# A change to a kernel

A Trainium2 kernel in raw Bass. Each change is traced through the code before it is run; then its result is given, and at the end why.

## The inputs

From the reference program:

~~~python
D_MODEL = 1024
BATCH = 1
SEQ = 256
DEPTH = 2
N_A_LAYERS = DEPTH // 2
N_B_LAYERS = DEPTH - N_A_LAYERS
D_FF = 2816
A_HEADS = 8
A_KEY_DIM = 128
A_VAL_DIM = D_MODEL // A_HEADS
A_FORGET_DIM = A_HEADS * A_KEY_DIM
A_VAL_WIDTH = A_HEADS * A_VAL_DIM
A_IN_WIDTH = 2 * A_FORGET_DIM + 2 * A_VAL_WIDTH
A_CHUNK = 64
B_WINDOWS = (128, 512, 2048)
B_DILATIONS = (1, 4, 16)
B_GROUPS = 3
B_HEADS = 16
B_HEAD_DIM = D_MODEL // B_HEADS
B_QKV_WIDTH = B_GROUPS * B_HEADS * B_HEAD_DIM
B_BLOCK = 128
NUM_BUCKETS = 32
MAX_DISTANCE = 2048
EPS = 1e-6
N_A_LAYERS_2 = DEPTH // 2
N_B_LAYERS_2 = DEPTH - N_A_LAYERS_2
HEAD_DIM = 64
SB_HEADS = D_MODEL // HEAD_DIM
SWA_Q_HEADS = D_MODEL // HEAD_DIM
SWA_KV_HEADS = 4
SWA_GROUP = SWA_Q_HEADS // SWA_KV_HEADS
WINDOW = 128
Q_BLOCK = 128
ROPE_THETA = 10000.0
RMS_EPS = 1e-6
FFN_RES_SCALE = 0.5
_drawn_inputs = setup_inputs
def setup_inputs(seed=0):
    out = dict(first_inputs(seed))
    for name, value in second_inputs(seed + 1).items():
        if name != "x":
            out[name + "_2"] = value
    return out
def setup_inputs(seed=0):
    import zlib
    import numpy as np
    out = dict(_drawn_inputs(seed))
    spreads = {}
    factors = {'k_gain': 3.381,
     'b_q_gain': 3.607,
     'ffn1_norm_2': 6.31,
     'mix_norm_2': 4.928,
     'ffn2_norm_2': 7.312,
     'kv_norm_2': 8.0,
     'swa_sinks_2': 166.074,
     'final_norm_2': 23.987}
    for name, (base, spread) in spreads.items():
        noise = np.random.default_rng([zlib.crc32(name.encode()), seed]).standard_normal(out[name].shape)
        drawn = base * np.exp(spread * noise) if base else spread * noise
        out[name] = __import__('jax').numpy.asarray(drawn.astype(out[name].dtype))
    for name, factor in factors.items():
        out[name] = (out[name] * factor).astype(out[name].dtype)
    return out
~~~

## The kernel

This version passes the check below. Parts that the changes do not touch are left out, as marked.

~~~python
# ... lines 1 to 3 stand in the diff
from concourse import mybir
ALU = mybir.AluOpType
ACT = mybir.ActivationFunctionType
AX = mybir.AxisListType
F32 = mybir.dt.float32
F32R = mybir.dt.float32r
I32 = mybir.dt.int32
P = 128
T = 256
# ... lines 13 to 15 left out
FC = FF // P
FPAIRS = FC // 2
W2 = 2 * P
NPAIR = KC // 2
# ... lines 20 to 25 stand in the diff
GROUPS = 3
WINDOWS = (128, 512, 2048)
DILATIONS = (1, 4, 16)
BUCKETS = 32
# ... lines 30 to 32 left out
A_HEADS = 8
# ... lines 34 to 37 left out
HALVES = {
    "k8": ((0, 4 * W2, 4), (4 * W2, 4 * W2, 4)),
    "k11": ((0, 6 * W2, 6), (6 * W2, 5 * W2, 5)),
}
SLOT = FC // 2 * W2
HALF = 6 * W2
def t5_bucket(dist):
    exact = BUCKETS // 2
    large = exact + (np.log(np.maximum(dist, 1) / exact) / np.log(MAX_DISTANCE / exact) * (BUCKETS - exact)).astype(np.int32)
    return np.where(dist < exact, dist, np.minimum(large, BUCKETS - 1)).astype(np.int32)
CONST_WIDTHS = [
    ("ident", P), ("ones", P), ("blk64", P), ("neg_suffix", P), ("neg_ones", P), ("rot", P), ("dup0", P), ("dup1", P),
# ... lines 50 to 57 left out
def constants():
# ... lines 59 to 64 left out
    put("ones", np.ones((P, P)))
    put("blk64", (i[:, None] // HD == i[None, :] // HD).astype(np.float32))
    put("neg_suffix", -(i[:, None] >= i[None, :]).astype(np.float32))
    put("neg_ones", -np.ones((P, P)))
# ... lines 69 to 100 left out
def build_program(nc, io, upto=None):
# ... lines 102 to 104 left out
    def sem(name):
        return ctx.enter_context(nc.semaphore(name))
# ... lines 107 to 158 left out
    LAST = len(updates) - 1
# ... lines 160 to 194 left out
    lb = sb("lb", [P, A_HEADS])
    oml = sb("oml", [P, A_HEADS])
# ... lines 197 to 204 left out
    r_col = sb("r_col", [P, P])
# ... lines 206 to 214 left out
    ident, ones = const("ident"), const("ones")
# ... lines 216 to 236 left out
    ps = ctx.enter_context(nc.psum_tensor("ps", [P, 8, 2 * T], F32))
# ... lines 238 to 248 left out
    slot_done = sem("slot_done")
    first_half_done = sem("first_half_done")
    evac_done = sem("evac_done")
# ... lines 252 to 277 left out
    r_col_ready = sem("r_col_ready")
# ... lines 279 to 308 left out
    def bank_of(fill):
        return ps[:, fill % 2, :]
# ... lines 311 to 324 left out
    before = dict(zip(order[1:], order))
# ... lines 326 to 329 left out
    hg_raw = [sb(f"hg_raw{n}", [P, 2 * T], F32, region) for n in range(2)]
    hg_exp = [sb(f"hg_exp{n}", [P, 2 * T], F32, region) for n in range(3)]
# ... lines 332 to 335 left out
    hg_g = sb("hg_g", [P, 2 * T], F32, region)
    hg_v = sb("hg_v", [P, 2, T // P, 2 * P], F32, region)
    hg_E = sb("hg_E", [P, 2, LEVELS, T], F32, region)
    hg_P = sb("hg_P", [P, 2, T], F32, region)
    hg_Pc = sb("hg_Pc", [P, 2, P], F32, region)
# ... lines 341 to 345 left out
    hg_osq = sq[:, 0:T]
    hg_mask_in, hg_zero = sem("hg_mask_in"), sem("hg_zero")
    hg_e = sem("hg_e")
    hg_d = sem("hg_d")
# ... lines 350 to 356 stand in the diff
    hg_on, hg_og, hg_ohi = sem("hg_on"), sem("hg_og"), sem("hg_ohi")
    HG_UNITS = A_HEADS // 2
    HG_QFI = 3 * HG_UNITS
    HG_SLOTS = HG_QFI + HG_UNITS
    HG_TICKS = HG_SLOTS + NPAIR
    HG_SCORES = 3
# ... lines 363 to 366 left out
    HG_GATE = tuple(max(HG_QFI + u + 1, HG_START[2 * u + 1] + 5) for u in range(HG_UNITS))
    def hg_heads(t, offset):
        return [hd for hd in range(A_HEADS) if HG_START[hd] + offset == t]
    def hg_units(t, offset):
        return [u for u in range(HG_UNITS) if HG_GATE[u] + offset == t]
    def hg_split(t):
# ... lines 373 to 378 stand in the diff
        return slice(T * (hd % 2), T * (hd % 2 + 1))
    def hg_half(ap, level, second):
        b = 1 << level
        return ap.rearrange("p (n b) -> p n b", b=2 * b)[:, :, b * second:b * second + b]
    hg_all = ps[:, HG_SCORES:HG_SCORES + 3, :].rearrange("p b n -> p (b n)")
    HG_OWN = (LEVELS - 1) * P
    HG_CROSS = HG_OWN + T
# ... lines 386 to 407 left out
        sem(n) for n in ("dl_scored", "dl_biased", "dl_neg", "dl_exp", "dl_rd", "dl_sc0", "dl_sc1")]
# ... lines 409 to 439 left out
    def dl_rows(a, g):
        odd = (a + (g == SWAPPED)) % 2
        return slice(HD * odd, HD * (odd + 1))
# ... lines 443 to 475 left out
        sem(n) for n in ("kv_rot", "kv_cos", "kv_sin", "kv_sum", "kv_dup", "kv_dupd")]
# ... lines 477 to 491 left out
        sem(n) for n in ("sw_rot", "sw_cos", "sw_sin", "sw_qr", "sw_scored", "sw_masked", "sw_neg", "sw_dm", "sw_exp", "sw_snk")]
    sw_dn, sw_rd, sw_sc0, sw_sc1, sw_turned, sw_PTd, sw_pv, sw_ohi, sw_zero = [
        sem(n) for n in ("sw_dn", "sw_rd", "sw_sc0", "sw_sc1", "sw_turned", "sw_PTd", "sw_pv", "sw_ohi", "sw_zero")]
# ... lines 495 to 500 left out
        S = sw_S[:, u % 2, :]
# ... lines 502 to 585 left out
    def _(pe):
        pe.sem_inc(slot_done, 2)
        pe.sem_inc(first_half_done, 2)
        def products(n, n2, par, kind, hi, lo, fill, bank, wait_x=None, mid=None):
            pe.wait_ge(evac_done, fill + 1)
# ... lines 591 to 608 left out
            mm.then_inc(slot_done, 1)
        def value_products(n, n2, par, kind, hi, lo, fill, bank, mid=None):
            pe.wait_ge(evac_done, fill + 1)
# ... lines 612 to 627 left out
            mm.then_inc(slot_done, 1)
        def wide_products(n, n2, par, kind, moving, fill, bank, waits, first=True, last=True, chunk0=0, mid=None):
            if first:
                pe.wait_ge(evac_done, fill + 1)
# ... lines 632 to 649 left out
            mm.then_inc(slot_done, 1)
        def sum_squares(e):
            pe.wait_ge(acc_done, NPAIR * (e + 1))
            nc.tensor.matmul(ps[:, BANK_SUM, 0:T], ones, acc[:, 0:T], start=True, stop=False)
            nc.tensor.matmul(ps[:, BANK_SUM, 0:T], ones, acc[:, T:2 * T], start=False, stop=True).then_inc(ss_ready, 1)
# ... lines 655 to 673 left out
        def out_slot(name, m, oT, o_base, mid):
# ... lines 675 to 681 left out
            if m == 0:
                pe.wait_ge(evac_done, st["fill"] + 2)
# ... lines 684 to 702 left out
            mm.then_inc(slot_done, 1)
        def hgrn():
# ... lines 705 to 708 left out
            def late(t):
                for hd in hg_heads(t, 5):
# ... lines 711 to 715 left out
                    nc.tensor.matmul(hg_sums(hd), ones, hg_osq[:, :], start=True, stop=True).then_inc(hg_oss, 1)
                for hd in hg_heads(t, 4):
                    par, col = hd // 2 % 2, slice(P * (hd % 2), P * (hd % 2 + 1))
                    pe.wait_ge(hg_sm, LEVELS * (hd + 1))
                    pe.wait_ge(hg_Pcr, hd + 1)
# ... lines 721 to 772 left out
        def dil():
            st, e, ek = stages["dil"], reads["dil"], reads["dil"] - 1
            def steps(point):
# ... lines 776 to 785 left out
                for two in dl_due(point, DL_PV):
                    u, c = divmod(two, 2)
                    pe.wait_ge(dl_PTd, 2 * two + 2)
                    pe.wait_ge(evac_done, st["fill"] + DL_UNIT * u + DL_UNIT - 1 + 3)
# ... lines 790 to 847 left out
        def stick():
# ... lines 849 to 860 left out
            def late(t):
                for u in sk_scores_at(t):
                    pe.wait_ge(evac_done, st["fill"] + 2 * u + 1 + 3)
# ... lines 864 to 878 left out
                for u in sk_values_at(t):
                    pe.wait_ge(sk_wr, u + 1)
                    pe.wait_ge(evac_done, st["fill"] + SK_QK + u + 3)
# ... lines 882 to 906 left out
        def swa_kv():
# ... lines 908 to 914 left out
            pe.wait_ge(evac_done, st["fill"] + 3)
# ... lines 916 to 921 left out
        def swa():
            st, e = stages["swa"], reads["swa"]
            def early(t):
                for u in sw_at(t, 1):
                    pe.wait_ge(evac_done, st["fill"] + u + 3)
# ... lines 927 to 968 left out
            pe.wait_ge(evac_done, stages["swa_kv"]["fill"] + 1 + 3)
# ... lines 970 to 1010 left out
        for t in range(T // P):
            for c in range(2):
                mm = nc.tensor.matmul(ps[:, BANK_LAST, t:t + 1], acc[:, T * c + P * t:T * c + P * (t + 1)], ones[:, 0:1],
# ... lines 1014 to 1016 left out
    def _(act):
# ... lines 1018 to 1022 left out
        def split_high(n, n2, par, kind, halves=(0, 1)):
# ... lines 1024 to 1026 left out
            for half in halves:
                off, size, _ = HALVES[kind][half]
                act.wait_ge(slot_done if half or wider else first_half_done, n + 1)
                act.wait_ge(w_arrived[2 * par + half], 16 * n2 + 16)
                nc.scalar.activation(whi[:, par, off:off + size], raw[:, 2 * par + half, :size], ACT.Copy).then_inc(hi_done, 1)
        def high_x(e, m, fill):
            act.wait_ge(evac_done, fill + 3)
            for which, col in updates[e][1]:
                for c in range(2 * m, 2 * m + 2):
                    nc.scalar.activation(operand[which][0][:, c, :], x[:, c, :], ACT.Copy,
                                         scale=gains[:, col + c:col + c + 1]).then_inc(xhi_done, 1)
            for c in range(2 * m, 2 * m + 2) if e == LAST else ():
                col = GAIN["final_norm_2"] + c
                nc.scalar.activation(fin[:, c, :], x[:, c, :], ACT.Copy, scale=gains[:, col:col + 1]).then_inc(final_y, 1)
# ... lines 1041 to 1043 left out
        def norm(e, cols=T):
            act.wait_ge(ms_ready, e + 1)
            nc.scalar.activation(ms_ln[:, 0:cols], ms[:, 0:cols], ACT.Ln).then_inc(ms_ln_done, 1)
            act.wait_ge(ms_ln_done, e + 1)
            nc.scalar.activation(r0[:, 0:cols], ms_ln[:, 0:cols], ACT.Exp, scale=-0.5).then_inc(r0_ready, 1)
# ... lines 1049 to 1051 left out
        def ffn(f):
            st = stages[f"up{f}"]
            def body(i):
# ... lines 1055 to 1057 left out
                act.wait_ge(slot_done, at(st, i, 0)[0] + 3)
                act.wait_ge(gr_done, p + 1)
                nc.scalar.activation(pair(gate[:, :]), wide(UP_BANKS[0], 0), ACT.Copy).then_inc(gate_copied, 1)
# ... lines 1061 to 1064 left out
                nc.scalar.activation(gate_e[:, :], gate[:, :], ACT.Exp, scale=-1.0).then_inc(gate_exp, 1)
                split_high(*ahead_of(st, i, 1), (0,))
                act.wait_ge(gate_den, p + 1)
                nc.scalar.activation(gate_e[:, :], gate_e[:, :], ACT.Ln).then_inc(gate_ln, 1)
                act.wait_ge(gate_ln, p + 1)
                nc.scalar.activation(gate_s[:, :], gate_e[:, :], ACT.Exp, scale=-1.0).then_inc(sig_ready, 1)
                act.wait_ge(slot_done, at(st, i, 1)[0] + 3)
                act.wait_ge(hT_ready, p + 1)
                nc.scalar.activation(pair(h[:, :]), wide(UP_BANKS[1], 0), ACT.Copy).then_inc(h_copied, 1)
                split_high(*ahead_of(st, i, 1), (1,))
                act.wait_ge(h_made, p + 1)
                nc.scalar.activation(hidden(i, 0), pair(h[:, :]), ACT.Copy).then_inc(hhi_done, 1)
# ... lines 1077 to 1084 left out
            st = stages[name]
            for pair_of in range(NPAIR) if m == NPAIR - 1 else ():
                high_x(update_of[name], pair_of, st["fill"] + pair_of)
            split_high(*ahead_of(st, m // 2, m % 2))
# ... lines 1089 to 1098 stand in the diff
                for hd in hg_heads(t, 1):
                    act.wait_ge(hg_dif, hd + 1)
                    nc.scalar.activation(hg_E[:, hd % 2, :, :], hg_E[:, hd % 2, :, :], ACT.Exp).then_inc(hg_dec, 1)
            def late(t):
                for hd in hg_heads(t, 5):
# ... lines 1104 to 1106 left out
                    nc.scalar.activation(hg_rms[:, :], hg_sums(hd), ACT.Ln, scale=1.0 / P, bias=eps[:, :]).then_inc(hg_oln, 1)
                    act.wait_ge(hg_oln, hd + 1)
                    nc.scalar.activation(hg_rms[:, :], hg_rms[:, :], ACT.Exp, scale=-0.5).then_inc(hg_or, 1)
                for u in hg_split(t):
                    act.wait_ge(hg_og, u + 1)
                    nc.scalar.activation(hg_oT[0][:, 2 * u:2 * u + 2, :], hg_out[:, 2 * u:2 * u + 2, :], ACT.Copy).then_inc(hg_ohi, 1)
                for hd in hg_heads(t, 4):
                    act.wait_ge(hg_o, hd + 1)
                    nc.scalar.activation(hg_out[:, hd, :], ps[:, HG_OUT, 0:T], ACT.Copy).then_inc(hg_oc, 1)
# ... lines 1116 to 1121 left out
            for t in range(HG_TICKS):
# ... lines 1123 to 1125 left out
                    act.wait_ge(bias_copied, 1)
                if 0 < t <= BIAS_STORES:
                    store_bias((t - 1) // 4, (t - 1) % 4)
                if t < HG_SLOTS:
# ... lines 1130 to 1147 stand in the diff
                            act.wait_ge(hg_ckd, 2 * u)
# ... lines 1149 to 1158 stand in the diff
                    if j == 0:
                        sigmoid_end(3 * u + 1, hg_exp[0][:, :])
                    if j == 1:
                        sigmoid_end(3 * u + 2, hg_exp[1][:, :])
                        if u == 0:
                            act.wait_ge(lb_ready, 7)
                            nc.scalar.activation(ln_oml[:, :], lbt[:, 3, :], ACT.Ln).then_inc(hg_ln, 1)
# ... lines 1166 to 1185 stand in the diff
            def load_bias(hd):
                src = bass.AP(bias_dram.tensor, hd * P * ROW + P - 1, [[ROW - 1, P], [HEADS * P * ROW, GROUPS], [1, T]])
                act.dma_start(dl_bias[:, hd % 2, :, :], src).then_inc((dl_bias_in0, dl_bias_in1)[hd % 2], 16)
            def steps(point):
                slot = dl_projected(point)
                if slot is not None and not dl_slot(slot)[2]:
# ... lines 1192 to 1195 left out
                    nc.scalar.activation(dl_rr[:, :], ps[:, BANK_SUM, :], ACT.Ln, scale=1.0 / HD, bias=eps[:, :]).then_inc(dl_ln, 1)
                    act.wait_ge(dl_ln, n + 1)
                    nc.scalar.activation(dl_rr[:, :], dl_rr[:, :], ACT.Exp, scale=-0.5).then_inc(dl_rrd, 1)
                for two in dl_due(point, DL_PV):
                    u, c = divmod(two, 2)
                    if c == 1:
                        act.wait_ge(dl_pv, two + 1)
                        nc.scalar.activation(flat(dl_oT[0][:, 2 * u:2 * u + 2, :]), ps[:, DL_OUT, :], ACT.Copy).then_inc(dl_ohi, 1)
                for hd in dl_due(point, DL_TURN):
# ... lines 1205 to 1207 left out
                    nc.scalar.activation(dl_PT[:, hd % 2, :], dl_ps, ACT.Copy).then_inc(dl_PTd, 1)
                for hd in dl_due(point, DL_SCORES):
                    act.wait_ge(dl_neg, hd + 1)
                    S = dl_S[:, hd % 2, :]
                    for tile, keys in ((1, T), (0, P)):
                        ex = nc.scalar.activation(dl_blocks(S, keys), dl_blocks(S, keys), ACT.Exp, bias=dl_nmax[:, hd % 2, tile:tile + 1],
# ... lines 1214 to 1217 left out
            def squared(t):
                n = dl_qk_number(t)
                act.wait_ge(evac_done, st["fill"] + t + 3)
# ... lines 1221 to 1228 left out
            for t in range(DL_TICKS):
                steps(2 * t)
                if t < DL_SLOTS:
                    n = st["base"] + t
                    split_high(n + 2, (n + 2) // 2, n % 2, kinds[n + 2], (0,))
                    if t == 0:
                        stage_norm("dil")
                        nc.scalar.activation(dl_blk[:, :], const("blk64"), ACT.Copy).then_inc(dl_blkr, 1)
# ... lines 1237 to 1242 left out
        def stick():
# ... lines 1244 to 1248 left out
            def late(t):
                for u in sk_scores_at(t):
# ... lines 1251 to 1255 left out
                    nc.scalar.activation(sk_e[:, :], sk_e[:, :], ACT.Exp, scale=-1.0).then_inc(sk_ex, 1)
                    act.wait_ge(sk_ex, u + 1)
                    nc.scalar.activation(sk_e[:, :], sk_e[:, :], ACT.Ln, bias=1.0).then_inc(sk_ln, 1)
                for u in sk_values_at(t):
                    act.wait_ge(sk_pv, u + 1)
                    nc.scalar.activation(flat(sk_oT[0][:, 2 * u:2 * u + 2, :]), ps[:, SK_OUT, :], ACT.Copy).then_inc(sk_ohi, 1)
            for t in range(SK_TICKS):
                n = st["base"] + t
                early(t)
                if t < SK_SLOTS:
                    if t == 0:
                        split_high(*ahead_of(st, 0, 0), (0,))
                        stage_norm("stick")
                        for tile, name in ((sk_mask, "neg_mask"), (sk_ident, "ident")):
                            nc.scalar.activation(tile[:, :], const(name), ACT.Copy).then_inc(sk_const, 1)
# ... lines 1271 to 1274 left out
        def swa_kv():
# ... lines 1276 to 1286 left out
            nc.scalar.activation(flat(kdup[:, :, :]), ps[:, KV_DUP:KV_DUP + 2, :].rearrange("p b n -> p (b n)"), ACT.Copy).then_inc(kv_dupd, 1)
        def swa():
            st = stages["swa"]
            def early(t):
                for u in sw_at(t, 3):
# ... lines 1292 to 1294 left out
                    nc.scalar.activation(sw_PT[:, :], sw_turn, ACT.Copy).then_inc(sw_PTd, 1)
            def late(t):
                for u in sw_at(t, 3):
                    act.wait_ge(sw_pv, u + 1)
                    nc.scalar.activation(flat(sw_oT[0][:, 2 * u:2 * u + 2, :]), ps[:, SW_OUT, :], ACT.Copy).then_inc(sw_ohi, 1)
                for u in sw_at(t, 1):
                    act.wait_ge(sw_neg, u + 1)
                    for a in range(4):
                        for tile in range(2):
                            S = sw_biased(u, a, tile)
                            nc.scalar.activation(S, S, ACT.Exp, bias=sw_nmax[:, u % 2, tile, a:a + 1],
# ... lines 1306 to 1359 left out
        nc.scalar.activation(out_sb[:, 0, :], ps[:, OUT_TURNED[0]:OUT_TURNED[0] + 2, :].rearrange("p b n -> p (b n)"), ACT.Copy,
                             scale=r[:, LAST % 2, 0:1]).then_inc(final_copied[0], 1)
    @block.vector
    def _(dve):
        dve.sem_inc(lo_done, 4)
        dve.sem_inc(evac_done, 2)
# ... lines 1366 to 1373 left out
        def update_x(e, m, source, scale):
            if e == 0:
                op = nc.vector.tensor_copy(xpair(m), source)
            else:
                op = nc.vector.scalar_tensor_tensor(xpair(m), source, scale, xpair(m), ALU.mult, ALU.add)
            op.then_inc(evac_done, 1)
# ... lines 1380 to 1388 left out
        def norm(e, between=None, cols=T, bank=BANK_SUM):
            dve.wait_ge(ss_ready, e + 1)
            nc.vector.tensor_scalar(ms[:, 0:cols], ps[:, bank, 0:cols], 1.0 / D, EPS, ALU.mult, ALU.add).then_inc(ms_ready, 1)
# ... lines 1392 to 1394 left out
            nc.vector.scalar_tensor_tensor(newton[:, 0, 0:cols], r0[:, 0:cols], -0.5, r0[:, 0:cols], ALU.mult, ALU.mult).then_inc(newton_a, 1)
            dve.wait_ge(newton_a, e + 1)
            nc.vector.tensor_tensor(newton[:, 1, 0:cols], newton[:, 0, 0:cols], ms[:, 0:cols], ALU.mult).then_inc(newton_b, 1)
            dve.wait_ge(newton_b, e + 1)
            nc.vector.scalar_tensor_tensor(r[:, e % 2, 0:cols], newton[:, 1, 0:cols], 1.5, r0[:, 0:cols], ALU.add, ALU.mult).then_inc(r_ready, 1)
# ... lines 1400 to 1405 left out
        def scaled(out, fill, e, factor=None):
            if factor is None:
                op = nc.vector.tensor_tensor(pair(out), pair(bank_of(fill)), r_of(e), ALU.mult)
            else:
                op = nc.vector.scalar_tensor_tensor(pair(out), pair(bank_of(fill)), factor, r_of(e), ALU.mult, ALU.mult)
            op.then_inc(evac_done, 1)
        def norm_columns(nth, e):
            dve.wait_ge(r_ready, e + 1)
            for tt in range(T // P):
                if tt or nth:
                    dve.wait_ge(r_col_ready, T // P * nth + tt)
                nc.vector.tensor_tensor_reduce(r_diag[:, :], r[:, e % 2, P * tt:P * (tt + 1)], ident, 1.0, 0.0, ALU.mult, ALU.max,
                                               r_col[:, tt:tt + 1]).then_inc(r_col_ready, 1)
            dve.wait_ge(r_col_ready, T // P * (nth + 1))
        def scaled_values(out, fill):
            for tt in range(T // P):
                op = nc.vector.tensor_scalar(out[:, tt, :], bank_of(fill)[:, W2 * tt:W2 * (tt + 1)], r_col[:, tt:tt + 1], None, ALU.mult)
            op.then_inc(evac_done, 1)
        def ffn(f):
            st, e = stages[f"up{f}"], reads[f"up{f}"]
            def body(i):
# ... lines 1427 to 1430 left out
                nc.vector.tensor_tensor(pair(gate[:, :]), wide(UP_BANKS[0], 1), pair(gate[:, :]), ALU.add).then_inc(evac_done, 1)
# ... lines 1432 to 1434 left out
                dve.wait_ge(evac_done, st["fill"] + 2 * i + 3)
# ... lines 1436 to 1439 left out
                nc.vector.tensor_scalar(gate_e[:, :], gate_e[:, :], EXP_MAX, 1.0, ALU.min, ALU.add).then_inc(gate_den, 1)
                split_low(*ahead_of(st, i, 1), (0,))
                dve.wait_ge(h_copied, p + 1)
                nc.vector.tensor_tensor(pair(h[:, :]), wide(UP_BANKS[1], 1), pair(h[:, :]), ALU.add).then_inc(evac_done, 1)
                dve.wait_ge(gs_done, p + 1)
                dve.wait_ge(evac_done, st["fill"] + 2 * i + 4)
# ... lines 1446 to 1449 left out
            for m in range(NPAIR):
                split_low(*ahead_of(st, m, 0))
                dve.wait_ge(slot_done, at(st, m, 1)[0] + 3)
                nc.vector.scalar_tensor_tensor(pair(xpair(m)), wide(DOWN_BANKS[m % 2], 1), 0.5, pair(xpair(m)), ALU.mult, ALU.add).then_inc(half_added, 1)
                dve.wait_ge(half_added, NPAIR * f + m + 1)
                nc.vector.scalar_tensor_tensor(pair(xpair(m)), wide(DOWN_BANKS[m % 2], 0), 0.5, pair(xpair(m)), ALU.mult, ALU.add).then_inc(evac_done, 1)
# ... lines 1456 to 1458 left out
        def out_slot(name, m):
            st, e = stages[name], update_of[name]
            for pair_of in range(NPAIR) if m == NPAIR - 1 else ():
                if pair_of < NPAIR - 1:
                    dve.wait_ge(out_ready, out_before(name) + pair_of + 1)
                else:
                    dve.wait_ge(slot_done, st["base"] + m + 3)
                update_x(e, pair_of, ps[:, OUT_BANKS[name][pair_of], :], 1.0)
                if pair_of > 1:
                    low_x(e, pair_of - 2)
            if m == NPAIR - 1:
                low_x(e, m - 1)
                low_x(e, m)
# ... lines 1472 to 1480 stand in the diff
                    dve.wait_ge(hg_dec, hd + 1)
                    dve.wait_ge(hg_qs, hd // 2 + 1)
                    for level in range(LEVELS):
                        op = nc.vector.tensor_tensor(hg_half(hg_E[:, hd % 2, level, :], level, 1), hg_half(hg_E[:, hd % 2, level, :], level, 1),
# ... lines 1485 to 1491 left out
            def late(t):
                if t != HG_GATE[-1]:
                    split_outputs(t)
                for hd in hg_heads(t, 3):
# ... lines 1496 to 1498 left out
                    dve.wait_ge(hg_S, hd + 1)
                    if hd > 1:
                        dve.wait_ge(hg_o, hd - 1)
                    for level in range(LEVELS - 1):
                        b = 1 << level
                        if level:
# ... lines 1505 to 1511 stand in the diff
                                              hg_all[:, HG_OWN:HG_OWN + T].rearrange("p (a t) -> p a t", a=2)).then_inc(hg_sm, 1)
                if t != HG_START[0] + 2:
                    queries(t)
                for hd in hg_heads(t, 5):
# ... lines 1516 to 1526 left out
            for t in range(HG_TICKS):
                if t < HG_SLOTS:
                    u, j = hg_slot(t)
                    n = st["base"] + t
                    if t == 1:
                        dve.wait_ge(lb_exp, 1)
                        nc.vector.tensor_tensor(lbt[:, 2, :], lbt[:, 0, :], lbt[:, 1, :], ALU.add).then_inc(lb_ready, 1)
                        dve.wait_ge(lb_ready, 2)
                        nc.vector.reciprocal(lbt[:, 3, :], lbt[:, 2, :]).then_inc(lb_ready, 1)
                        dve.wait_ge(lb_ready, 3)
                        nc.vector.tensor_tensor(lbt[:, 2, :], lbt[:, 0, :], lbt[:, 3, :], ALU.mult).then_inc(lb_ready, 1)
                        nc.vector.tensor_tensor(oml[:, :], lbt[:, 1, :], lbt[:, 3, :], ALU.mult).then_inc(lb_ready, 1)
                        dve.wait_ge(lb_ready, 5)
# ... lines 1540 to 1551 stand in the diff
                        if v:
                            dve.wait_ge(hg_dif, 2 * v)
                        for a in range(2):
                            cols = slice(T * a, T * (a + 1))
                            nc.vector.tensor_tensor_scan(hg_c[:, cols], ones[:, 0:1].broadcast_to([P, T]),
                                                         hg_exp[1][:, cols], 0.0, ALU.mult, ALU.add).then_inc(hg_cum, 1)
                        for a in range(2):
                            hd, cols = 2 * v + a, slice(T * a, T * (a + 1))
                            dve.wait_ge(hg_l, 3 * v + 3)
# ... lines 1561 to 1589 stand in the diff
                        nc.vector.tensor_copy(aux[:, :], ps[:, HG_VBANK, P:P + AUX]).then_inc(aux_ready, 1)
                        dve.wait_ge(aux_ready, 1)
                        l0, l1 = aux[:, 0:A_HEADS], aux[:, A_HEADS:2 * A_HEADS]
                        nc.vector.tensor_tensor(lbt[:, 2, :], l0, l1, ALU.max).then_inc(lb_ready, 1)
# ... lines 1594 to 1602 left out
        def dil():
            st, e, ek = stages["dil"], reads["dil"], reads["dil"] - 1
            def steps(point):
# ... lines 1606 to 1633 left out
                for hd in dl_due(point, DL_SCORES):
# ... lines 1635 to 1639 left out
                    for tile, keys in ((1, T), (0, P)):
                        nc.vector.tensor_tensor_reduce(dl_blocks(S, keys), dl_scores(keys), dl_bias[:, hd % 2, :, T - keys:T],
                                                       1.0, -3.0e38, ALU.add, ALU.max, dl_max[:, hd % 2, tile:tile + 1]).then_inc(dl_biased, 1)
# ... lines 1643 to 1648 left out
            for t in range(DL_TICKS):
                steps(2 * t)
                if t < DL_SLOTS:
                    n = st["base"] + t
                    u, j, values = dl_slot(t)
                    dve.wait_ge(slot_done, n + 3)
                    if values:
                        if u > 1:
                            dve.wait_ge(dl_pv, 2 * (u - 1))
                        scaled_values(dl_v[:, u % 2, j - 2 * GROUPS, :, :], st["fill"] + t)
                    else:
# ... lines 1660 to 1662 left out
                        scaled(dl_t[:, t % 2, :], st["fill"] + t, ek if j % 2 else e)
# ... lines 1664 to 1674 left out
        def stick():
            st, e = stages["stick"], reads["stick"]
            def late(t):
                for u in sk_scores_at(t):
# ... lines 1679 to 1681 left out
                    nc.vector.scalar_tensor_tensor(sk_sp[:, :], sk_all, 0.0, sk_e[:, :], ALU.max, ALU.add).then_inc(sk_spd, 1)
# ... lines 1683 to 1689 left out
            for t in range(SK_TICKS):
# ... lines 1691 to 1695 left out
                dve.wait_ge(slot_done, n + 3)
                if t < SK_QK:
# ... lines 1698 to 1700 left out
                    if t % 2 == 0:
                        for odd in range(2):
                            rows = slice(HD * odd, HD * (odd + 1))
                            op = nc.vector.scalar_tensor_tensor(pair(sk_q[rows, u % 2, odd, :]), pair(bank_of(st["fill"] + t)[rows, :]), HD ** -0.5,
                                                                r_of(e)[rows, :, :], ALU.mult, ALU.mult)
                        op.then_inc(evac_done, 1)
                    else:
                        scaled(sk_k[:, u % 2, :], st["fill"] + t, e)
                else:
# ... lines 1710 to 1712 left out
                    scaled_values(sk_v[:, u % 2, :, :], st["fill"] + t)
                split_low(n + 2, (n + 2) // 2, n % 2, kinds[n + 2], (0, 1) if t else (1,))
                late(t)
        def swa_kv():
# ... lines 1717 to 1719 left out
            for j in range(2):
                dve.wait_ge(slot_done, st["base"] + j + 3)
# ... lines 1722 to 1732 left out
            nc.vector.tensor_tensor(kv_c[:, :], kv_c[:, :], kv_s[:, :], ALU.add).then_inc(kv_sum, 1)
            split_low(*ahead_of(st, 0, 1))
        def swa():
            st, e = stages["swa"], reads["swa"]
            def early(t):
                for u in sw_at(t, 1):
# ... lines 1739 to 1746 left out
                    for odd in range(2):
                        rows = slice(HD * odd, HD * (odd + 1))
                        op = nc.vector.tensor_tensor(sw_q[rows, u % 2, odd, :], sw_c[rows, u % 2, :], sw_s[rows, :], ALU.add)
                    op.then_inc(sw_qr, 1)
            def late(t):
# ... lines 1752 to 1755 left out
                for u in sw_at(t, 1):
# ... lines 1757 to 1759 left out
                    for a in range(4):
                        for tile in range(2):
                            keys = T if tile else P
                            nc.vector.tensor_tensor_reduce(sw_biased(u, a, tile), sw_scores(a, tile), swa_mask[:, T - keys:T], 1.0,
                                                           sinks[:, 4 * u + a:4 * u + a + 1], ALU.add, ALU.max,
# ... lines 1765 to 1768 left out
                    nc.vector.tensor_tensor(sw_sink[:, u % 2, :, :], sw_nmax[:, u % 2, :, :],
                                            sinks[:, 4 * u:4 * u + 4].unsqueeze(1).broadcast_to([P, 2, 4]), ALU.add).then_inc(sw_dm, 1)
            def last(t):
                for u in sw_at(t, 2):
                    dve.wait_ge(sw_snk, u + 1)
                    dve.wait_ge(sw_exp, 8 * u + 8)
                    nc.vector.tensor_tensor(sw_den[:, u % 2, :, :], sw_sum[:, u % 2, :, :], sw_sink[:, u % 2, :, :], ALU.add).then_inc(sw_dn, 1)
# ... lines 1776 to 1782 left out
            for t in range(SW_TICKS):
                early(t)
                last(t)
                if t < SW_UNITS:
                    dve.wait_ge(slot_done, st["base"] + t + 3)
# ... lines 1788 to 1790 left out
                    scaled(sw_t[:, t % 2, :], st["fill"] + t, e, HD ** -0.5)
# ... lines 1792 to 1827 left out
        norm(LAST, cols=T // P, bank=BANK_LAST)
# ... lines 1829 to 1833 left out
    def _(pool):
        pool.sem_inc(gr_done, 1)
        pool.sem_inc(hT_ready, 1)
        def squares(e, m, fill):
            pool.wait_ge(evac_done, fill + 3)
# ... lines 1839 to 1842 left out
            elif m == NPAIR - 1:
                pool.wait_ge(acc_done, NPAIR * e + m)
                pool.wait_ge(sq_last_done, e + 1)
                nc.gpsimd.tensor_tensor(acc[:, :], acc[:, :], sq_last[:, :], ALU.add).then_inc(acc_done, 1)
            else:
# ... lines 1848 to 1850 left out
                nc.gpsimd.tensor_tensor(acc[:, :], acc[:, :], sq[:, :], ALU.add).then_inc(acc_done, 1)
# ... lines 1852 to 1868 left out
        def hgrn():
            nc.gpsimd.memset(hg_P[:, :, :], 0.0).then_inc(hg_zero, 1)
            for t in range(HG_TICKS):
                for u in range(HG_UNITS):
                    if t == HG_QFI + u + 1:
# ... lines 1874 to 1880 stand in the diff
                    if u > 1:
                        pool.wait_ge(hg_S, 2 * u - 2)
                    nc.gpsimd.tensor_tensor(hg_q[:, u % 2, :], hg_raw[0][:, :], hg_exp[0][:, :], ALU.mult).then_inc(hg_qs, 1)
                for hd in hg_heads(t, 4):
# ... lines 1885 to 1888 left out
                for hd in hg_heads(t, 0):
                    c, ck = hg_c[:, hg_cols(hd)], hg_ck[:, hg_cols(hd)]
                    pool.wait_ge(hg_ckd, hd + 1)
                    if hd > 1:
                        pool.wait_ge(hg_S, hd - 1)
# ... lines 1894 to 1900 left out
                for u in hg_units(t, 0):
                    pool.wait_ge(hg_on, 2 * u + 2)
                    pool.wait_ge(hg_gs, u + 1)
                    out = flat(hg_out[:, 2 * u:2 * u + 2, :])
                    nc.gpsimd.tensor_tensor(out, out, hg_g[:, :], ALU.mult).then_inc(hg_og, 1)
# ... lines 1906 to 1917 left out
        def swa_kv():
            st = stages["swa_kv"]
            pool.wait_ge(evac_done, st["fill"] + 3)
            pool.wait_ge(kv_rope_in, 32)
            nc.gpsimd.tensor_tensor(pair(kv_c[:, :]), pair(kv_t[:, :]), rope_of(0), ALU.mult).then_inc(kv_cos, 1)
        def swa():
            st = stages["swa"]
            nc.gpsimd.memset(sw_q[:, :, :, :], 0.0).then_inc(sw_zero, 1)
            for u in range(SW_UNITS + 1):
                if u < SW_UNITS:
                    pool.wait_ge(evac_done, st["fill"] + u + 3)
# ... lines 1929 to 1964 left out
def kernel(**inputs):
    import concourse.bacc as bacc
    from concourse.bass_utils import run_bass_kernel_spmd
# ... lines 1968 to 1977 left out
~~~

## The check

Each version is built for the chip and then run in the instruction-level simulator with its race detector on. The run must end, and the outputs must be finite and agree with the reference within bounds. A version can fail by a data race, a semaphore race, a deadlock, NaN or inf, wrong values, a read of memory that it has not written, or a refusal by the build. The simulator fills memory that was never written with NaN and refuses most reads of bytes that still belong to an earlier tile.

## Change 1, to the kernel above

~~~diff
--- before.py
+++ after.py
@@ -1,3 +1,4 @@
+import math
 from contextlib import ExitStack
 import numpy as np
 import concourse.bass as bass
@@ -20,6 +21,7 @@
 EPS = 1e-6
 EXP_MAX = 2.0 ** 60
 GATE_MIN = 2.0 ** -60
+GATE_MAX_IN = 60.0 * math.log(2.0)
 NEG = -1e30
 HEADS = 16
 HD = 64
@@ -350,7 +352,7 @@
     hg_l = sem("hg_l")
     hg_s = sem("hg_s")
     hg_qs, hg_gs = sem("hg_qs"), sem("hg_gs")
-    hg_f, hg_ln, hg_lf, hg_cum, hg_ckd = [sem(n) for n in ("hg_f", "hg_ln", "hg_lf", "hg_cum", "hg_ckd")]
+    hg_ln, hg_lf, hg_cum, hg_ckd = [sem(n) for n in ("hg_ln", "hg_lf", "hg_cum", "hg_ckd")]
     hg_dif, hg_dec = sem("hg_dif"), sem("hg_dec")
     hg_qd, hg_S, hg_sm, hg_Pcr = [sem(n) for n in ("hg_qd", "hg_S", "hg_sm", "hg_Pcr")]
     hg_o, hg_oc, hg_os2, hg_oss, hg_oln, hg_or = [sem(n) for n in ("hg_o", "hg_oc", "hg_os2", "hg_oss", "hg_oln", "hg_or")]
@@ -373,6 +375,8 @@
         return [u for u in range(HG_UNITS) if HG_GATE[u] + (u < HG_UNITS - 1) == t]
     def hg_slot(t):
         return (t // 3, t % 3) if t < HG_QFI else (t - HG_QFI, 3)
+    def hg_gate(u):
+        return hg_exp[2 * (u % 2)]
     def hg_sums(hd):
         return ps[:, HG_VBANK if HG_START[hd] + 5 < HG_SLOTS else HG_OUT, T:2 * T]
     def hg_cols(hd):
@@ -1089,10 +1093,11 @@
         def hgrn():
             st = stages["hgrn"]
             def sigmoid_exp(n, out, source, scale):
+                act.wait_ge(hg_d, n)
                 nc.scalar.activation(out, source, ACT.Exp, scale=scale).then_inc(hg_e, 1)
             def sigmoid_end(n, tile):
-                act.wait_ge(hg_d, n)
-                nc.scalar.activation(tile, tile, ACT.Ln).then_inc(hg_l, 1)
+                act.wait_ge(hg_e, n)
+                nc.scalar.activation(tile, tile, ACT.Ln, bias=ones[:, 0:1]).then_inc(hg_l, 1)
                 act.wait_ge(hg_l, n)
                 nc.scalar.activation(tile, tile, ACT.Exp, scale=-1.0).then_inc(hg_s, 1)
             def decays(t):
@@ -1130,18 +1135,27 @@
                     u, j = hg_slot(t)
                     n = st["base"] + t
                     if j == 2:
-                        act.wait_ge(hg_f, 2 * u + 2)
-                        nc.scalar.activation(hg_exp[1][:, :], hg_exp[1][:, :], ACT.Ln).then_inc(hg_lf, 1)
+                        act.wait_ge(hg_s, 3 * u + 2)
+                        for a in range(2):
+                            hd, cols = 2 * u + a, slice(T * a, T * (a + 1))
+                            lf = nc.scalar.activation(hg_exp[1][:, cols], hg_exp[1][:, cols], ACT.Ln, scale=oml[:, hd:hd + 1], bias=lb[:, hd:hd + 1])
+                        lf.then_inc(hg_lf, 1)
                     if t == 0:
                         split_high(*ahead_of(st, 0, 0), (0,))
                         stage_norm("hgrn")
                     split_high(n + 2, (n + 2) // 2, n % 2, kinds[n + 2], (0, 1) if t else (1,))
-                    if j != 2:
-                        act.wait_ge(evac_done, st["fill"] + t + 3)
+                    if j == 2:
+                        act.wait_ge(slot_done, n + 3)
+                        act.wait_ge(evac_done, st["fill"] + t + 2)
+                        act.wait_ge(r_col_ready, T // P)
+                        if u > 1:
+                            act.wait_ge(hg_o, 2 * u - 2)
+                        for tt in range(T // P):
+                            op = nc.scalar.activation(hg_v[:, u % 2, tt, :], bank_of(st["fill"] + t)[:, W2 * tt:W2 * (tt + 1)], ACT.Copy,
+                                                      scale=r_col[:, tt:tt + 1])
+                        op.then_inc(evac_done, 1)
                     if j == 0:
-                        if u:
-                            act.wait_ge(hg_qs, u)
-                        sigmoid_exp(3 * u + 1, hg_exp[0][:, :], hg_raw[0][:, :], -1.0)
+                        sigmoid_exp(3 * u + 1, hg_exp[0][:, :], hg_exp[0][:, :], -1.0)
                     if j == 1:
                         if u:
                             act.wait_ge(hg_cum, 2 * u)
@@ -1149,10 +1163,7 @@
                         sigmoid_exp(3 * u + 2, hg_exp[1][:, :], hg_raw[1][:, :], -1.0)
                         sigmoid_exp(3 * u + 3, hg_exp[2][:, :], hg_raw[1][:, :], 1.0)
                     if j == 3:
-                        act.wait_ge(hg_qs, HG_UNITS)
-                        if u:
-                            act.wait_ge(hg_gs, u)
-                        sigmoid_exp(HG_QFI + u + 1, hg_exp[0][:, :], hg_raw[u % 2][:, :], -1.0)
+                        sigmoid_exp(HG_QFI + u + 1, hg_gate(u)[:, :], hg_gate(u)[:, :], -1.0)
                     if t == HG_START[0] + 1:
                         decays(t)
                     late(t)
@@ -1166,20 +1177,25 @@
                             act.wait_ge(hg_ln, 1)
                         if u > 1:
                             act.wait_ge(hg_S, 2 * u - 2)
-                        act.wait_ge(hg_d, 3 * u + 3)
-                        nc.scalar.activation(hg_exp[2][:, :], hg_exp[2][:, :], ACT.Ln).then_inc(hg_l, 1)
+                        act.wait_ge(hg_e, 3 * u + 3)
+                        nc.scalar.activation(hg_exp[2][:, :], hg_exp[2][:, :], ACT.Ln, bias=ones[:, 0:1]).then_inc(hg_l, 1)
                         act.wait_ge(hg_l, 3 * u + 3)
                         for a in range(2):
                             cols = slice(T * a, T * (a + 1))
                             ex = nc.scalar.activation(hg_k[:, u % 2, cols], hg_exp[2][:, cols], ACT.Exp, scale=-1.0, bias=ln_oml[:, 2 * u + a:2 * u + a + 1])
                         ex.then_inc(hg_s, 1)
                     if j == 3:
-                        sigmoid_end(HG_QFI + u + 1, hg_exp[0][:, :])
+                        sigmoid_end(HG_QFI + u + 1, hg_gate(u)[:, :])
                     if t != HG_START[0] + 1:
                         decays(t)
                 else:
                     late(t)
                     out_slot("hgrn_out", t - HG_SLOTS)
+                for hd in hg_heads(t, 3):
+                    act.wait_ge(hg_S, hd + 1)
+                    if hd > 1:
+                        act.wait_ge(hg_o, hd - 1)
+                    nc.scalar.activation(hg_Pc[:, hd % 2, :], hg_all[:, HG_CROSS:HG_CROSS + P], ACT.Copy).then_inc(hg_Pcr, 1)
             act.wait_ge(bias_stored, 16 * BIAS_STORES)
         def dil():
             st = stages["dil"]
@@ -1472,9 +1488,6 @@
             split_low(*ahead_of(st, m // 2, m % 2))
         def hgrn():
             st, e = stages["hgrn"], reads["hgrn"]
-            def sigmoid_one(n, tile):
-                dve.wait_ge(hg_e, n)
-                nc.vector.tensor_scalar(tile, tile, EXP_MAX, 1.0, ALU.min, ALU.add).then_inc(hg_d, 1)
             def queries(t):
                 for hd in hg_heads(t, 2):
                     q = hg_q[:, hd // 2 % 2, hg_cols(hd)]
@@ -1505,7 +1518,6 @@
                             dve.wait_ge(hg_sm, LEVELS * hd + level)
                         nc.vector.copy_predicated(hg_half(hg_P[:, hd % 2, :], level, 1), hg_mask[:, level, :].rearrange("p (n b) -> p n b", b=b).bitcast(I32),
                                                   hg_all[:, P * level:P * (level + 1)].rearrange("p (n b) -> p n b", b=b)).then_inc(hg_sm, 1)
-                    nc.vector.tensor_copy(hg_Pc[:, hd % 2, :], hg_all[:, HG_CROSS:HG_CROSS + P]).then_inc(hg_Pcr, 1)
                     dve.wait_ge(hg_sm, LEVELS * hd + LEVELS - 1)
                     nc.vector.copy_predicated(hg_P[:, hd % 2, :].rearrange("p (a t) -> p a t", a=2),
                                               ident.unsqueeze(1).broadcast_to([P, 2, P]).bitcast(I32),
@@ -1540,12 +1552,6 @@
                         nc.vector.tensor_scalar(lb[:, :], lbt[:, 2, :], GATE_MIN, None, ALU.max).then_inc(lb_ready, 1)
                         nc.vector.tensor_scalar(lbt[:, 3, :], oml[:, :], GATE_MIN, None, ALU.max).then_inc(lb_ready, 1)
                         dve.wait_ge(lb_ready, 7)
-                    if j == 2:
-                        dve.wait_ge(hg_s, 3 * u + 2)
-                        for a in range(2):
-                            hd, cols = 2 * u + a, slice(T * a, T * (a + 1))
-                            nc.vector.tensor_scalar(hg_exp[1][:, cols], hg_exp[1][:, cols], oml[:, hd:hd + 1], lb[:, hd:hd + 1],
-                                                    ALU.mult, ALU.add).then_inc(hg_f, 1)
                     if t % 3 == 0 and 0 < t <= HG_QFI:
                         v = t // 3 - 1
                         dve.wait_ge(hg_lf, v + 1)
@@ -1561,29 +1567,26 @@
                             dve.wait_ge(hg_cum, hd + 1)
                             nc.vector.scalar_tensor_tensor(hg_ck[:, cols], hg_exp[2][:, cols], ln_oml[:, hd:hd + 1], hg_c[:, cols],
                                                            ALU.subtract, ALU.add).then_inc(hg_ckd, 1)
-                    dve.wait_ge(slot_done, n + 3)
-                    if j == 0 and u:
-                        dve.wait_ge(hg_qs, u)
-                    if j == 1 and u:
-                        dve.wait_ge(hg_e, 3 * u)
-                    if j == 2 and u > 1:
-                        dve.wait_ge(hg_o, 2 * u - 2)
-                    if j == 3:
-                        dve.wait_ge((hg_qs, hg_e, hg_gs)[min(u, 2)], (HG_UNITS, HG_QFI, u - 1)[min(u, 2)])
-                    if j == 2:
-                        scaled_values(hg_v[:, u % 2, :, :], st["fill"] + t)
-                    else:
-                        scaled(hg_raw[(0, 1, None, u % 2)[j]][:, :], st["fill"] + t, e)
+                    if j != 2:
+                        raw_in = hg_raw[(0, 1, None, u % 2)[j]][:, :]
+                        dve.wait_ge(slot_done, n + 3)
+                        if t:
+                            dve.wait_ge(evac_done, st["fill"] + t + 2)
+                        if j == 0 and u:
+                            dve.wait_ge(hg_qs, u)
+                        if j == 1 and u:
+                            dve.wait_ge(hg_e, 3 * u)
+                        if j == 3:
+                            dve.wait_ge((hg_qs, hg_e, hg_gs)[min(u, 2)], (HG_UNITS, HG_QFI, u - 1)[min(u, 2)])
+                        scaled(raw_in, st["fill"] + t, e)
+                        dve.wait_ge(evac_done, st["fill"] + t + 3)
+                        if j == 1:
+                            nc.vector.tensor_scalar(raw_in, raw_in, GATE_MAX_IN, -GATE_MAX_IN, ALU.min, ALU.max).then_inc(hg_d, 2)
+                        else:
+                            nc.vector.tensor_scalar((hg_exp[0] if j == 0 else hg_gate(u))[:, :], raw_in, -GATE_MAX_IN, None, ALU.max).then_inc(hg_d, 1)
                     if t == HG_START[0] + 2:
                         queries(t)
                     split_low(n + 2, (n + 2) // 2, n % 2, kinds[n + 2], (0, 1) if t else (1,))
-                    if j == 0:
-                        sigmoid_one(3 * u + 1, hg_exp[0][:, :])
-                    if j == 1:
-                        sigmoid_one(3 * u + 2, hg_exp[1][:, :])
-                        sigmoid_one(3 * u + 3, hg_exp[2][:, :])
-                    if j == 3:
-                        sigmoid_one(HG_QFI + u + 1, hg_exp[0][:, :])
                     if t == 0:
                         dve.wait_ge(late_turned, 1)
                         nc.vector.tensor_copy(gains[:, FIRST_ROWS:GAIN_ROWS], ps[:, HG_VBANK, 0:GAIN_ROWS - FIRST_ROWS])
@@ -1874,7 +1877,7 @@
                         pool.wait_ge(hg_s, HG_QFI + u + 1)
                         if u:
                             pool.wait_ge(hg_og, u)
-                        nc.gpsimd.tensor_tensor(hg_g[:, :], hg_raw[u % 2][:, :], hg_exp[0][:, :], ALU.mult).then_inc(hg_gs, 1)
+                        nc.gpsimd.tensor_tensor(hg_g[:, :], hg_raw[u % 2][:, :], hg_gate(u)[:, :], ALU.mult).then_inc(hg_gs, 1)
                 if t % 3 == 2 and t < HG_QFI:
                     u = t // 3
                     pool.wait_ge(hg_s, 3 * u + 1)
~~~

### Trace

1. Hunks in order.
 - Imports `math`; adds `GATE_MAX_IN = 60 ln 2`.
 - Drops semaphore `hg_f`; adds `hg_gate(u)`, which is `hg_exp[0]` for even u and `hg_exp[2]` for odd u.
 - ACT `sigmoid_exp` waits `hg_d`; `sigmoid_end` waits `hg_e`, and its Ln takes `bias=ones[:, 0:1]`.
 - ACT at j==2: Ln with scale `oml` and bias `lb`, into `hg_exp[1]`, `hg_lf`; it also evacuates `hg_v` from `bank_of`, incrementing `evac_done`.
 - ACT at j==0 and j==3: Exp in place on `hg_exp[0]` or the gate tile.
 - ACT at offset 3: copies `hg_Pc` from `hg_all`, `hg_Pcr`; the DVE copy is removed.
 - DVE: `sigmoid_one` and the `hg_f` block go; clamps are added, which increment `hg_d`; waits on `evac_done` are added.
 - Pool: `hg_gs` reads `hg_gate(u)`.

2. `hg_d` counts. DVE gives 1 at j==0, 2 at j==1, 1 at j==3. For u=0: 1, then 3. ACT asks n=1 at j==0, n=2 and 3 at j==1. For u=3: before t=9 the count is 9, t=9 gives 10, t=10 gives 12; ACT asks 10, 11, 12. At t=12..15 it asks 13..16 and DVE gives 13..16. The increment of 2 comes from one instruction. The skill overview speaks of compute semaphores counting by 1, set against the 16 of DMA; it shows no refusal of a larger addend. No printed line settles it further, and the count itself agrees.

3. `hg_e` counts: ACT still increments once per exponential, so 3 per unit, 12 by t=10, 16 by t=15. `sigmoid_end(3u+1)` runs at j==1, after both j==1 exponentials are issued; it needs `hg_e` of 3u+1. The explicit wait covers the read of the just-written tile. `hg_l` and `hg_s` keep their order: 3u+1, 3u+2, 3u+3.

4. Values. Formerly min(exp, 2^60)+1, Ln, Exp(-). Now the argument is limited so that exp is about 2^60 at most, and Ln adds 1 through its bias. For f both signs of the argument are exponentiated, and `GATE_MAX_IN, -GATE_MAX_IN, ALU.min, ALU.max` bounds both. At j==0 and j==3 the clamp goes to another tile, so `hg_raw` stays unclamped for Pool's product. The forget gate's `oml*s + lb` becomes Ln's affine step; the Trainium skill's ScalarE page gives func(scale*in+bias) with per-partition pointers. Values agree.

5. Who writes the new operands? `ones` is a constant; ACT reaches hgrn after `ms_ready`, which follows `ss_ready`, a matmul reading `ones`, so the load is ordered transitively. `oml` and `lb`: ACT passes `act.wait_ge(lb_ready, 7)` at t=1, ahead of the j==2 Ln at t=2. `r_col`: ACT waits `r_col_ready >= 2`, the two increments of `norm_columns` with nth 0. That call is in left-out lines, but the old DVE `scaled_values` at t=2 needed it earlier on the same queue.

6. Does DVE overwrite `hg_exp[0]` early? At t=3 it waits `hg_qs >= 1`, so Pool has read `hg_raw[0]` and `hg_exp[0]` for unit 0; Pool itself waited for ACT's last write through `hg_s`. At t=12: `hg_qs >= 4`. At t=14: `hg_gs >= 1`, Pool's read of gate 0. These close.

7. Does DVE overwrite `hg_exp[2]` early? First at t=13. Its last readers are ACT's `hg_k` Exp at t=10 and DVE's own subtract for v=3 at t=12. DVE waits `hg_lf >= 4` at t=12; that Ln is later on ACT's queue than the `hg_k` pair, and the skill's PSUM page makes ACT strict FIFO with updates at completion. At t=15: `hg_gs >= 2`, so gate 1 has been read. Closed.

8. `hg_exp[1]`: ACT's Ln at j==2 waits `hg_s >= 3u+2`; DVE's scan waits `hg_lf >= v+1`; ACT's next write waits `hg_cum >= 2u`. Raw tile 1 is rewritten only after `hg_e >= 3u`, or `hg_e >= 12` at t=13, or `hg_gs >= 2` at t=15. The removed `hg_f` has no surviving waiter.

9. `evac_done` now has two incrementers. Could they cross? Take fill F at t=1, so evac(1)=F+4. ACT at t=2 waits `F+2+2` = F+4, then raises it to F+5. DVE at t=3 waits `F+3+2` = F+5 before raising it to F+6. Middle trip t=8: ACT waits F+10 and gives F+11; DVE at t=9 waits F+11. Last j==2, t=11: ACT gives F+14; DVE at t=12 waits F+14. The order is forced. PE's `fill + 1` still means that the fill two earlier is evacuated, so no bank is rewritten under ACT's read.

10. `hg_v` reuse: ACT waits `hg_o >= 2u-2`, as DVE did. PE's reading waits are partly left out, but `hg_Pcr >= hd+1` comes from ACT later than the unit's `hg_v` copy, so it implies that data.

11. Deadlock at t=8: ACT waits for slot 8 and `hg_o >= 2`. Head 1's output needs `hg_sm` and `hg_Pcr`, both produced at offset 3, one tick earlier than PE's offset 4; DVE formerly blocked at the same point. ACT's Pc copy closes its tick, after `late`, so at tick 7 it precedes tick 8's waits. No cycle appears among the printed lines.

12. `hg_Pc`: ACT waits `hg_S >= hd+1` and, past head 1, `hg_o >= hd-1`, the same guards as before. Could PE overwrite `hg_all` for the next head before ACT has read it? PE waits `hg_Pcr >= hd+1` at offset 4, printed early in `late`; the score matmuls are in left-out lines, so their place after it is likely but not printed.

13. Do ACT and DVE meet in one PSUM bank? `LEVELS` is not printed; with blocks up to 64 inside P=128 it would be 8, giving `HG_OWN` = 896 and `HG_CROSS` = 1152. `hg_all` spans banks 3 to 5, so Pc lies in bank 5 and the own block (896..1151) spans banks 4 and 5. Nothing printed orders ACT's read against DVE's last `copy_predicated`. The skill's PSUM page counts read against read as a collision on silicon. Both are reads of disjoint columns, so no data dependence is broken; whether the simulator's detector flags such a pair is not stated. DVE first runs seven chained predicated copies, which gives ACT time but does not guarantee separation.

14. Weighing. Counts, values, tile reuse and semaphore order hold. The riskiest new access is ACT's `hg_Pc` read: `act.wait_ge(hg_S, hd + 1)` closes it as data, while the bank 5 read pair stays open as a possible conflict. Being read-only on both sides, it is judged less likely to be reported than not. The forecast is a pass, with a bank conflict as the main alternative.

Verdict before the run: it passes the check (chance of passing: 63 in 100).

### Result

The version failed with a data race.

~~~text
PsumBankConflict: PSUM bank conflict (core 0): DVE READ(ps) and the earlier Activation READ(ps) both use PSUM bank 5, partitions 0-31, and nothing orders them: the earlier instruction is Activation instruction #225 and engine DVE is only synchronized with Activation instructions through #221.
Prior Instruction I-11376 : ACT Activation wait:S[hg_S]>=1 out=[dt.float32@hg_Pc_set:[[256, 128], [1, 128]]] in=[dt.float32@ps_set+2688:[[4096, 128], [1, 128]], 0, 1, 0] func=ActivationFunctionType.Copy  update:S[hg_Pcr]++1
Current Instruction I-14118 : DVE CopyPredicated wait:S[hg_sm]>=7 out=[dt.float32@hg_P_set:[[512, 128], [1, 256]]] in=[dt.int32@cst_set:[[1152, 128], [0, 2], [1, 128]], dt.float32@ps_set+2432:[[4096, 128], [1, 256]]]  update:S[hg_sm]++1
~~~

## Trying a fix

Step 13 found it: I-11376 (`hg_S>=1`, offset 2688) is ACT's `hg_Pc` copy for head 0, I-14118 (`hg_sm>=7`, offset 2432) DVE's own-block read in bank 5. A repair can order them; a DVE wait on `hg_Pcr` also makes final `hg_sm` imply ACT's read.

~~~diff
--- before.py
+++ after.py
@@ -1519,4 +1519,5 @@
                         nc.vector.copy_predicated(hg_half(hg_P[:, hd % 2, :], level, 1), hg_mask[:, level, :].rearrange("p (n b) -> p n b", b=b).bitcast(I32),
                                                   hg_all[:, P * level:P * (level + 1)].rearrange("p (n b) -> p n b", b=b)).then_inc(hg_sm, 1)
+                    dve.wait_ge(hg_Pcr, hd + 1)
                     dve.wait_ge(hg_sm, LEVELS * hd + LEVELS - 1)
                     nc.vector.copy_predicated(hg_P[:, hd % 2, :].rearrange("p (a t) -> p a t", a=2),
~~~

DVE's last predicated copy now starts after ACT's bank 5 read of that head, and the final `hg_sm` again follows `hg_Pcr`, as before the change. The new risk is a deadlock, because ACT copies at the end of its tick. The DVE results that ACT needs there, such as `hg_d`, likely come before DVE's `late`. A second fault hidden in the moved evacuations weighs more, but a pass is expected. Chance of passing: 79 in 100.

The patched version passed the check.

The pass confirms that the missing order was between these two reads and shows no deadlock in this run; the patched version was not run on a chip. The forecast's "likely come before DVE's `late`" rested on left-out lines. The patch cures the fault and keeps the copy on ACT; it gives up the overlap of ACT's copy with DVE's last `copy_predicated`. Another way to order the pair, not run here, is a wait before ACT's copy for `hg_sm` of `LEVELS * (hd + 1)`.

## Why change 1 failed

The deciding rule is in the Trainium skill's PSUM page: two different engines that access one bank and quadrant at the same time collide, reads against reads and disjoint columns included. Before the change the `hg_Pc` copy was a `tensor_copy` on DVE, whose queue is strict FIFO, so one engine made both reads. A chip whose two reads overlap in time raises `PSUM_COLLISION` and mostly returns wrong data to the readers.

The trace in hindsight. Step 13 found the exact pair and the missing order, and left open whether the detector reports it. The PSUM page cited there says that semaphores must guard by bank and quadrant, not by address.

Step 14 errs with "Being read-only on both sides, it is judged less likely to be reported than not". Its remark that `hg_S` closes the read as data is right, but `hg_S` orders both readers only after PE and not against each other. The seven chained copies are a delay, as step 13 itself says, and a delay is no order. The verdict should have followed from the missing wait for `hg_Pcr` on DVE, which the patched version supplies.

The counts in steps 2, 3 and 9 recount correctly. Step 3 does misplace one call: `sigmoid_end(3 * u + 1, hg_exp[0][:, :])` stands under `if j == 0:`, not at j==1 after both of its exponentials. The slip is harmless, because the wait for `hg_e` of 3u+1 is met by the exponential of that same tick.

To carry over. When a PSUM read moves from one engine to another, list every read and write that the other engines make by bank and quadrant, and demand an order, by a wait or a chain of waits, for each pair that shares a bank and quadrant, even for two reads of disjoint columns.
